# A change to a kernel

A Trainium2 kernel in raw Bass. Each change is traced through the code before it is run; then its result is given, and at the end why.

## The inputs

From the reference program:

~~~python
D_MODEL = 1024
BATCH = 1
SEQ = 256
DEPTH = 4
CHUNK = 64
N_MIXERS = 3
EPS = 1e-6
D_FF = 4 * D_MODEL
MEM_LEN = 256
X_HEADS = 4
X_HEAD_DIM = 256
X_WIDTH = X_HEADS * X_HEAD_DIM
SSM_D_INNER = 2 * D_MODEL
SSM_HEAD_DIM = 64
SSM_HEADS = SSM_D_INNER // SSM_HEAD_DIM
SSM_GROUPS = 8
SSM_HPG = SSM_HEADS // SSM_GROUPS
SSM_STATE = 128
SSM_CONV = 4
SSM_BC = SSM_GROUPS * SSM_STATE
SSM_CONV_DIM = SSM_D_INNER + 2 * SSM_BC
SSM_IN = SSM_D_INNER + SSM_CONV_DIM + SSM_HEADS + X_WIDTH
DIFF_HEADS = 8
DIFF_HEAD_DIM = 64
DIFF_V_DIM = 2 * DIFF_HEAD_DIM
DIFF_QK = DIFF_HEADS * 2 * DIFF_HEAD_DIM
DIFF_WIDTH = DIFF_HEADS * DIFF_V_DIM
DIFF_IN = 2 * DIFF_QK + DIFF_WIDTH + X_WIDTH
Q_BLOCK = 128
SGU_BLOCK = 128
SGU_GROUPS = 8
SGU_WIDTH = D_MODEL
SGU_GROUP_DIM = SGU_WIDTH // SGU_GROUPS
SGU_IN = 2 * SGU_WIDTH + X_WIDTH
N_SSM = (DEPTH + 2) // 3
N_DIFF = (DEPTH + 1) // 3
N_SGU = DEPTH // 3
kernel_name = 'hybrid_streaming_encoder_trunk'
~~~

The reference program's inputs, by name, type and shape:

~~~text
x: float32 [1, 256, 1024]
mem: float32 [1, 256, 1024]
norm_mix: float32 [4, 1024]
norm_ffn: float32 [4, 1024]
mem_norm: float32 [1024]
w_mem_kv: float32 [4, 1024, 2048]
xq_norm: float32 [4, 256]
xk_norm: float32 [4, 256]
w_ff1: float32 [4, 1024, 4096]
w_ff2: float32 [4, 4096, 1024]
w_in_ssm: float32 [2, 1024, 7200]
ssm_conv_w: float32 [2, 4, 4096]
ssm_conv_b: float32 [2, 4096]
ssm_dt_bias: float32 [2, 32]
ssm_a_log: float32 [2, 32]
ssm_d: float32 [2, 32]
ssm_gate_norm: float32 [2, 2048]
w_out_ssm: float32 [2, 3072, 1024]
w_in_diff: float32 [1, 1024, 4096]
diff_q_norm: float32 [1, 64]
diff_k_norm: float32 [1, 64]
diff_lq1: float32 [1, 64]
diff_lk1: float32 [1, 64]
diff_lq2: float32 [1, 64]
diff_lk2: float32 [1, 64]
diff_sub_norm: float32 [1, 128]
w_out_diff: float32 [1, 2048, 1024]
w_in_sgu: float32 [1, 1024, 3072]
sgu_v_norm: float32 [1, 1024]
sgu_w_s: float32 [1, 8, 128, 128]
sgu_b_s: float32 [1, 8, 128]
w_out_sgu: float32 [1, 2048, 1024]
~~~

## The kernel

This version passes the check below. Parts that the changes do not touch are left out, as marked.

~~~python
import math
from contextlib import ExitStack
import numpy as np
import concourse.bass as bass
from concourse import mybir
F32 = mybir.dt.float32
F32R = mybir.dt.float32r
I32 = mybir.dt.int32
ALU = mybir.AluOpType
ACT = mybir.ActivationFunctionType
AX = mybir.AxisListType
P = 128
D, SEQ, DEPTH, DFF = 1024, 256, 4, 4096
MEM = 256
TT = SEQ // P
XH, XD = 4, 256
DIN, SH, SG, SHD, SN, TAPS = 2048, 32, 8, 64, 128, 4
HPG = SH // SG
GW = DIN // SG
BC = SG * SN
XBC = DIN + 2 * BC
# ... lines 22 to 25 left out
UK = 2
UNIT = UK * COLS
RING = 4
AHEAD = 4
KIND = [i % 3 for i in range(DEPTH)]
SSM, DIFF, SGU = 0, 1, 2
# ... lines 32 to 35 left out
PC = {}
# ... lines 37 to 39 left out
    PC[_name] = _n
# ... lines 41 to 44 left out
CN = {"ident": 0, "upto": 128, "after": 256, "dist": 384, "sgu_mask": 384 + 384}
NCN = CN["sgu_mask"] + 128
# ... lines 47 to 58 left out
        self.banks, self.readers = banks, (act, dve)
        self.done = self.act = self.dve = 0
        self.before = []
# ... lines 62 to 71 left out
        self.done = plan.n_jobs
# ... lines 73 to 80 left out
class Plan:
    def __init__(self):
        self.steps, self.units, self.release = [], [], []
        self.n_jobs = self.n_act = self.n_dve = self.n_used = 0
        self.last, self.pair, self.misc = {}, 1, (4, 5, 6, 7)
        self.misc_at = 0
        self.threads, self.parts, self.n = [], {}, {}
# ... lines 88 to 90 left out
    def count(self, what):
        self.n[what] = self.n.get(what, 0) + 1
        return self.n[what]
    def step(self, kind, **kw):
        kw["kind"] = kind
        kw.setdefault("w", len(self.units))
        self.steps.append(kw)
        self.n[kind, "placed"] = self.n.get((kind, "placed"), 0) + 1
        a, d, p = COST.get(kind, (0, 0, 0))
        self.work(a, d, p)
        return kw
# ... lines 102 to 109 left out
        banks = (2 * self.pair, 2 * self.pair + 1)
        self.until(lambda: all(b not in self.last or self.last[b].is_read() for b in banks))
        return Job(self, banks, act, dve)
    def misc_job(self, act, dve, read=True):
        for _ in range(len(self.misc)):
            self.misc_at += 1
            bank = self.misc[self.misc_at % len(self.misc)]
            if bank not in self.last or self.last[bank].is_read():
                break
        job = Job(self, (bank,), act, dve)
        job.finish(self)
        if read:
            job.read_act(self)
            job.read_dve(self)
        return job
# ... lines 125 to 155 left out
    def unit(self, form, src, weight, job, first, last, part, at=None, nf=0, then=None):
# ... lines 157 to 161 left out
        else:
            self.n_used += 1
            self.release.append(("used", self.n_used))
        on = self.low_part_on(u)
        self.lo_on.append(on)
# ... lines 167 to 173 stand in the diff
    def block(self, form, src, weight, col, job, then):
        for n in range(4):
            self.unit(form, src, (weight, n * UK, col), job, n == 0, n == 3, self.parts[src][n], ((2 * n, 2 * n + 1),) * 2,
                      then=then if n == 3 else None)
    def evac(self, job, evac, **kw):
# ... lines 179 to 181 left out
    def turn(self, src, m, dst, hi, lo, gain, ready):
        job = self.misc_job(True, True)
        self.step("turn", src=src, m=m, dst=dst, hi=hi, lo=lo, gain=gain, ready=ready, job=job)
        return job
    def sum_squares(self, src, nb, x_dve=0):
        self.step("ssq", src=src, nb=nb, n=self.count("ssq"), x_dve=x_dve, rms=self.n.get("rms", 0), rms_ffn=self.n.get("rms_ffn", 0))
    def rms(self, what):
        n = self.count("rms")
        self.step("rms", what=what, n=n, ssq=self.n["ssq"])
        return n
# ... lines 192 to 211 stand in the diff
            yield 2
            for m in range(2):
                tj = self.misc_job(True, False)
                self.step("nt_turn", m=m, nt=job.dve, dst=dst, tile=tile + 2 * m, gain=gain, job=tj)
            self.ready[dst, tile // 4] = tj.act
# ... lines 217 to 223 stand in the diff
        return job
    def key(self, i, n):
        self.normed("mem", ("w_mem_kv", i), n * COLS, 2, ("m", self.r_m), "kT", n, ("xk", i))
    def value(self, i, n):
        self.v_act[n] = self.plain("nat", "mem", ("w_mem_kv", i), (2 + n) * COLS, "v", nb=n, r=("m", self.r_m))
# ... lines 229 to 236 left out
        job = self.misc_job(True, True, read=False)
# ... lines 238 to 253 left out
        job = self.misc_job(True, True)
        self.step("x_out", n=n, h=h, pT=pT.act, v=self.v_act[h // 2].act, job=job)
        self.parts["cross", h] = job
    def cross(self, i, spacing):
        for h in range(XH):
            while ("kT", h // 2) not in self.ready or ("qT", h // 2) not in self.ready:
                yield 1
            self.spawn(self.head(i, h))
# ... lines 262 to 278 stand in the diff
            kind, l = KIND[i], count[KIND[i]]
            count[kind] += 1
            self.ready, self.v_act = {}, {}
            (self.ssm, self.diff, self.sgu)[kind](i, l)
            self.ffn(i)
        assert not self.threads
    def x_norm(self, i):
        for nb in range(2):
            self.sum_squares("x", nb, self.x_halves[nb])
        r = self.rms("x")
        n = self.count("xn")
# ... lines 290 to 295 stand in the diff
                yield 1
    def accumulators(self):
        a = Job(self, (2 * self.pair ^ 2, (2 * self.pair ^ 2) + 1), False, True)
        b = Job(self, (2 * self.pair, 2 * self.pair + 1), False, True)
# ... lines 300 to 348 left out
            self.unit("nat", "act", (name, tile, nb * COLS), job, n == 0, last, self.parts[key], at, then=then)
        last = len(order) - 2
# ... lines 351 to 358 left out
    def ffn(self, i):
# ... lines 360 to 374 left out
        def unit(b, k, job, nb, last, then):
            t0 = (4 * b + k) % 24
            self.unit("nat", "act", (("w_ff2", i), 4 * b + k, nb * COLS), job, b == 0 and k == 0, last, None, ((t0, t0 + 1),) * 2,
                      nf=i * nblk + b + 1, then=then)
# ... lines 379 to 392 left out
        assert not self.threads
        what, gain = "store", None
        if i + 1 < DEPTH:
            what, gain = ("scale", i + 1) if KIND[i + 1] == SSM else ("turn", ("norm_mix", 8 * (i + 1)))
# ... lines 397 to 404 stand in the diff
        if i == 0:
            self.step("lam_dot")
        self.until(lambda: len(self.parts["hT"]) == 4)
        self.shared = True
        job = self.misc_job(False, True, read=False)
        job.done = 0
        self.n_jobs -= 1
        self.unit("dt", "hT", ("dt", l, 0), job, True, True, self.parts["hT"][3], then=lambda: self.spawn(self.dt_chain(i, l, job)))
        conv, xs_act, z_act = {}, {}, {}
        self.decay_act = None
        def silu(job, ft):
# ... lines 416 to 422 left out
            if ft < 16:
                yield 1, "xs_turn"
                jobs = [self.misc_job(True, False) for _ in range(TT)]
# ... lines 426 to 441 left out
        def groups():
            yield from prepare(0, 0)
            for g in range(SG):
                n = l * SG + g
                yield 1, "ssd_a"
# ... lines 447 to 463 stand in the diff
                while g // 2 not in z_act:
                    yield 1
                self.step("ssd_o", g=g, n=n, h_act=jobs["H"].act, z_act=z_act[g // 2], job=self.misc_job(False, True))
                self.spawn(square(g), 1)
# ... lines 468 to 482 left out
        for what, k in (("bc", 16), ("bc", 24), ("xs", 0), ("z", 0), ("xs", 1), ("bc", 20), ("z", 1), ("bc", 28), ("q", 0), ("xs", 2), ("z", 2),
                        ("xs", 3), ("q", 1), ("z", 3), ("v", 0), ("v", 1)):
# ... lines 485 to 511 left out
        job = self.misc_job(True, False)
# ... lines 513 to 544 left out
        def heads():
            for h in range(DH):
                while ("dq", h // 4) not in self.ready or ("dk", h // 4) not in self.ready or h // 4 not in dv_act:
                    yield 1
                self.spawn(one(h))
                yield 4
# ... lines 551 to 626 left out
def bass_trunk(nc, A, out):
    plan = Plan()
    steps, NU = plan.steps, len(plan.units)
    ctx = ExitStack()
    with ctx:
        at = [-(-nc.sbuf_base // 64) * 64]
        def sb(name, shape, dt=F32, offset=None):
            size = -(-int(np.prod(shape[1:])) * (2 if dt == mybir.dt.bfloat16 else 4) // 32) * 32
            if offset is None:
                offset = at[0]
                at[0] += size
            return nc.alloc_sbuf_tensor_at(name, shape, dt, offset=offset)
# ... lines 639 to 642 left out
        hT = (sb("hT_hi", [P, 8, SEQ], F32R), sb("hT_lo", [P, 8, SEQ], F32R))
# ... lines 644 to 647 left out
        memT = (sb("memT_hi", [P, 8, MEM], F32R), sb("memT_lo", [P, 8, MEM], F32R))
        kT = sb("kT", [P, 8, MEM])
        v = sb("v", [P, TT, D])
        raw = sb("raw", [P, RING, UNIT])
        w_hi_t = sb("w_hi_t", [P, RING, UNIT], F32R)
        w_lo_t = sb("w_lo_t", [P, RING, UNIT], F32R)
        mix = sb("mix", [P, TT, DIN])
        qT = sb("qT", [P, 8, SEQ])
        consts = sb("consts_sb", [P, NCN])
# ... lines 657 to 663 stand in the diff
        o_s2 = here()
        at[0] += 8192
        xdt = sb("xdt", [P, 2, TT, GW])
        xw = sb("xw", [P, GW])
        hst = xw
        Bn = sb("Bn", [P, P])
        cbm = sb("cbm", [P, TT, P])
# ... lines 671 to 673 left out
        bcT = sb("bcT", [P, 16, SEQ], F32, o_act)
# ... lines 675 to 681 left out
        mv_hi = sb("mv_hi", [P, TT, HPG * P], F32R, o_s2)
        mv_lo = [sb("mv_lo0", [P, HPG * P], F32R, o_act + 22 * SEQ * 4), sb("mv_lo1", [P, HPG * P], F32R, o_act + (24 + 22) * SEQ * 4)]
        E = sb("E", [P, TT, HPG * P], F32, o_s2 + 4096)
# ... lines 685 to 688 left out
        sgain = sb("sgain", [P, D], F32, o_s2)
        o_free = o_rw + RW["lq1"] * 4
        after_r = sb("after_r", [P, P], F32R, o_free)
        adt_hi = sb("adt_hi", [P, 2 * SH], F32R, o_free + P * 4)
        adt_lo = sb("adt_lo", [P, 2 * SH], F32, o_free + P * 4 + 2 * SH * 4)
# ... lines 694 to 703 stand in the diff
        dnb, dsm, drs = stat(8), stat(8), stat(8)
        ssy, r_y = stat(16), stat(16)
        gq8, gx16, gsub, lam, lam2 = stat(1), stat(8), stat(1), stat(2), stat(1)
        expa, decay = stat(32), stat(64)
        dts = [xdt[:, 0, k // 4, 64 * (k % 4):64 * (k % 4) + 64] for k in range(8)]
# ... lines 709 to 712 left out
        ps = ctx.enter_context(nc.psum_tensor("ps", [P, 8, 512], F32))
        def sem(name):
            return ctx.enter_context(nc.semaphore(name))
# ... lines 716 to 718 left out
        job_done, act_free, dve_free = sem("job_done"), sem("act_free"), sem("dve_free")
        ident_in, gain_in, pc_in, consts_in, rows_in, x_in, stored = [sem(n) for n in ("ident_in", "gain_in", "pc_in", "consts_in", "rows_in", "x_in", "stored")]
        mem_in = [sem(f"mem_in{m}") for m in range(4)]
# ... lines 722 to 724 left out
        sumsq, r_new, r_ffn_new, xn_new = sem("sumsq"), sem("r_new"), sem("r_ffn_new"), sem("xn_new")
        red_new, rn_new, pool_chain = sem("red_new"), sem("rn_new"), sem("pool_chain")
        conv_in, conv_out = sem("conv_in"), sem("conv_out")
        dt_abs, dt_exp, adt_new = sem("dt_abs"), sem("dt_exp"), sem("adt_new")
        mv_new, m_new, xdt_new, xw_new, yg_new, yg_sq = [sem(n) for n in ("mv_new", "m_new", "xdt_new", "xw_new", "yg_new", "yg_sq")]
# ... lines 730 to 733 left out
        ready_sems = {"mem_in0": mem_in[0], "mem_in1": mem_in[1], "mem_in2": mem_in[2], "mem_in3": mem_in[3], "xn_new": xn_new, "mix_new": mix_new, "dve_free": dve_free}
        ident = consts[:, CN["ident"]:CN["ident"] + P]
        upto = consts[:, CN["upto"]:CN["upto"] + P]
        after = consts[:, CN["after"]:CN["after"] + P]
        dist = consts[:, CN["dist"]:CN["dist"] + 384]
        sgu_mask = consts[:, CN["sgu_mask"]:CN["sgu_mask"] + P]
        def col(name, k=0):
# ... lines 741 to 746 stand in the diff
            g = step["gain"]
            if g is None:
                return None
            if g[0] == "dsub":
# ... lines 751 to 761 left out
        block = ctx.enter_context(nc.Block())
        @block.sync
        def _(sp):
            half = D // 2
            m_in = A["mem"].rearrange("a (t p) d -> p (a t) d", p=P)
            x_rows = A["x"].rearrange("a (t p) d -> p (a t) d", p=P)
            def mem_part(m):
                c = slice(m * 2 * P, (m + 1) * 2 * P)
# ... lines 770 to 785 stand in the diff
            sp.dma_start(pc[:, g.stop:NPC], A["percol"][:, g.stop:NPC]).then_inc(pc_in, 16)
            sp.dma_start(rw[:, :], A["rows"].partition_broadcast(P)).then_inc(rows_in, 16)
            sp.dma_start(consts[:, P:], A["consts"][:, P:]).then_inc(consts_in, 16)
            for u in range(RING, NU):
                sp.wait_ge(w_lo[plan.lo_on[u - RING]], plan.lo_n[u - RING])
                weights(u)
            x_out = out.rearrange("a (t p) d -> p (a t) d", p=P)
            sp.wait_ge(dve_free, plan.x_halves[0])
            sp.dma_start(x_out[:, :, 0:half], x[:, :, 0:half]).then_inc(stored, 16)
            for t in range(TT):
                sp.wait_ge(tail_added, t + 1)
                sp.dma_start(x_out[:, t, half:D], x[:, t, half:D]).then_inc(stored, 16)
            sp.wait_ge(stored, 48)
        @block.gpsimd
        def _(pool):
            links = [0]
            low = [0]
            def link(ins):
                links[0] += 1
                ins.then_inc(pool_chain, 1)
                pool.wait_ge(pool_chain, links[0])
            def rsqrt(y, total, width):
                n = total.shape[-1]
                m, b = ta[:, 0:n], tb[:, 0:n]
                link(pool.tensor_scalar(m, total, 1.0 / width, EPS, ALU.mult, ALU.add))
                link(pool.tensor_scalar(y.bitcast(I32), m.bitcast(I32), -0.5, RSQRT_SEED, ALU.mult, ALU.add))
                for k in range(3):
                    link(pool.tensor_tensor(b, m, y, ALU.mult))
                    link(pool.tensor_tensor(b, b, y, ALU.mult))
                    link(pool.tensor_scalar(b, b, -0.5, 1.5, ALU.mult, ALU.add))
                    ins = pool.tensor_tensor(y, y, b, ALU.mult)
                    if k < 2:
                        link(ins)
                return ins
            def over(a, groups, width):
                return a.unsqueeze(2).to_broadcast([P, groups, width])
            def heads(a, n=HPG):
                return a.rearrange("p (h c) -> p h c", h=n)
# ... lines 824 to 833 left out
            for s in steps:
                k = s["kind"]
                lo_to(s["w"] + AHEAD if k == "mm" else s["w"] + AHEAD - 1)
                if k == "rms":
# ... lines 838 to 850 stand in the diff
                    if g == 0:
                        pool.wait_ge(consts_in, 16)
                        pool.wait_ge(rows_in, 16)
                        pool.wait_ge(setup_done, 2)
# ... lines 855 to 859 left out
                    else:
                        pool.wait_ge(job_done, s["done"])
# ... lines 862 to 866 left out
                    ins.then_inc(mv_new, 1)
# ... lines 868 to 876 left out
                elif k == "group_r":
                    pool.wait_ge({"yg_sq": yg_sq, "act_free": act_free, "sg_red": sg_red}[s["squares"][0]], s["squares"][1])
                    a, n = s["first"], s["count"]
                    rsqrt(r_y[:, a:a + n], ssy[:, a:a + n], {SSM: GW, DIFF: 2 * DHD, SGU: SGW}[s["what"]]).then_inc(gr_new, 1)
            lo_to(NU)
        @block.tensor
        def _(pe):
            def banks_free(job):
                for b in job.before:
                    if b.act:
                        pe.wait_ge(act_free, b.act)
                    if b.dve:
                        pe.wait_ge(dve_free, b.dve)
# ... lines 890 to 893 left out
            for s in steps:
# ... lines 895 to 937 left out
                elif k == "turn":
# ... lines 939 to 941 left out
                    for f in range(2):
                        for t in range(TT):
                            mm = pe.transpose(ps[:, b, f * SEQ + t * P:f * SEQ + (t + 1) * P], src[:, t, (2 * m + f) * P:(2 * m + f + 1) * P], ident)
                    mm.then_inc(job_done, 1)
                elif k == "nt_turn":
                    banks_free(s["job"])
                    pe.wait_ge(dve_free, s["nt"])
                    m, b = s["m"], s["job"].banks[0]
                    for f in range(2):
                        for t in range(TT):
                            mm = pe.transpose(ps[:, b, f * SEQ + t * P:f * SEQ + (t + 1) * P], nt[:, t, (2 * m + f) * P:(2 * m + f + 1) * P], ident)
                    mm.then_inc(job_done, 1)
                elif k == "dt_turn":
                    banks_free(s["job"])
                    pe.wait_ge(dve_free, s["dtT"])
                    for t in range(TT):
                        mm = pe.transpose(ps[:, s["job"].banks[0], t * SH:(t + 1) * SH], dtT[0:SH, t * P:(t + 1) * P], ident[0:SH, 0:SH])
                    mm.then_inc(job_done, 1)
                elif k == "decay":
# ... lines 961 to 965 left out
                    pe.matmul(ps[:, b, SH:2 * SH], upto, adt[:, SH:2 * SH], start=True, stop=True).then_inc(job_done, 1)
                elif k == "xs_turn":
                    pe.wait_ge(conv_out, s["conv"])
                    for t, job in enumerate(s["jobs"]):
                        banks_free(job)
                        for f in range(4):
                            mm = pe.transpose(ps[:, job.banks[0], f * P:(f + 1) * P], xsT[:, f, t * P:(t + 1) * P], ident)
# ... lines 973 to 992 stand in the diff
                    pe.wait_ge(xw_new, n + 1)
                    pe.wait_ge(act_free, s["bn"])
                    pe.matmul(ps[:, jobs["H"].banks[0], 0:GW], Bn[:, :], xw[:, :], start=True, stop=True).then_inc(job_done, 1)
                    for b in range(TT):
                        job = jobs["Y", b]
                        banks_free(job)
                        pe.wait_ge(m_new, 2 * n + b + 1)
                        for h in range(HPG):
                            c0 = h * P - (h % 2) * SHD
                            mm = pe.matmul(ps[:, job.banks[0], c0:c0 + P], E[:, b, h * P:(h + 1) * P],
                                           xdt[:, g % 2, b, (h // 2) * P:(h // 2 + 1) * P], start=True, stop=True, skip_group_check=True)
                        mm.then_inc(job_done, 1)
                elif k == "ssd_o":
# ... lines 1006 to 1008 left out
                    pe.matmul(ps[:, job.banks[0], 0:GW], bcT[:, 8 + g, P:2 * P], hst[:, :], start=True, stop=True).then_inc(job_done, 1)
                elif k == "d_score":
                    h = s["h"]
                    pe.wait_ge(act_free, s["qk"])
                    for m, job in enumerate(s["jobs"]):
# ... lines 1014 to 1016 left out
                        pe.matmul(ps[:, job.banks[0], P:P + SEQ], dqT[r, h, P:2 * P], dkT[r, h, :], start=True, stop=True,
                                  skip_group_check=True).then_inc(job_done, 1)
                elif k == "d_turn":
# ... lines 1020 to 1025 left out
                    pe.transpose(ps[:, b, 2 * P:3 * P], a[:, 2 * P:3 * P], ident).then_inc(job_done, 1)
# ... lines 1027 to 1054 left out
                elif k == "x_turn":
# ... lines 1056 to 1062 left out
                    mm.then_inc(job_done, 1)
                elif k == "x_out":
# ... lines 1065 to 1068 left out
                    for c in range(2):
                        for mt in range(2):
                            e0 = s["h"] * XD + c * P
                            mm = pe.matmul(ps[:, s["job"].banks[0], c * SEQ:(c + 1) * SEQ], v[:, mt, e0:e0 + P],
                                           pT[:, mt * SEQ:(mt + 1) * SEQ], start=mt == 0, stop=mt == 1, skip_group_check=True)
                    mm.then_inc(job_done, 1)
        @block.scalar
        def _(act):
            links = [0]
            cast = [0]
            def link(ins):
                links[0] += 1
                ins.then_inc(act_chain, 1)
                act.wait_ge(act_chain, links[0])
            def cast_to(n):
                while cast[0] < min(n, NU):
# ... lines 1085 to 1089 left out
                        act.wait_ge(w_lo[plan.lo_on[u - RING]], plan.lo_n[u - RING])
                    act.activation(w_hi_t[:, u % RING, :], raw[:, u % RING, :], ACT.Copy).then_inc(w_hi, 1)
                    cast[0] += 1
            def scale_of(s):
                if not s["r"]:
# ... lines 1095 to 1100 stand in the diff
            act.wait_ge(act_chain, links[0])
            act.wait_ge(gain_in, 16)
            for s in steps:
                k = s["kind"]
                cast_to(s["w"] + AHEAD if k == "mm" else s["w"] + AHEAD - 1)
                if k == "setup":
                    act.wait_ge(pc_in, 32)
                elif k == "sgu_load":
                    act.wait_ge(ff_lo, s["nf"])
                    act.dma_start(wsT[:, :, :], A["sgu_wT"]).then_inc(sg_in, 16)
                    act.dma_start(sgain[:, :], A["sgu_gain"].partition_broadcast(P)).then_inc(sg_in, 16)
                elif k == "lam":
                    act.wait_ge(setup_done, 2)
                    act.activation(lam, lam, ACT.Exp).then_inc(expa_done, 1)
                elif k == "expa":
                    act.wait_ge(rows_in, 16)
                    act.activation(expa[:, :], rw[:, RW["a_log"] + SH * s["l"]:RW["a_log"] + SH * (s["l"] + 1)], ACT.Exp).then_inc(expa_done, 1)
                elif k == "ssq":
                    sums = ss_mem if s["src"] == "mem" else ss_x
                    if s["src"] == "mem":
                        act.wait_ge(mem_in[2 * s["nb"]], 16)
                        act.wait_ge(mem_in[2 * s["nb"] + 1], 16)
                    else:
                        act.wait_ge(x_in, 16)
                        if s["rms"] > 1:
                            act.wait_ge(r_new, s["rms"])
                        act.wait_ge(r_ffn_new, s["rms_ffn"])
                        if s["x_dve"]:
                            act.wait_ge(dve_free, s["x_dve"])
# ... lines 1130 to 1136 left out
                elif k == "turn":
                    job, hi, g = s["job"], T[s["dst"]][0], gains(s)
                    b = job.banks[0]
                    act.wait_ge(job_done, job.done)
# ... lines 1141 to 1143 left out
                elif k == "nt_turn":
                    dst = {"kT": kT, "qT": qT, "dq": dqT, "dk": dkT}[s["dst"]]
                    act.wait_ge(job_done, s["job"].done)
                    if s["dst"] == "qT":
                        i = s["gain"][1]
                        for f in range(2):
                            ins = act.activation(dst[:, s["tile"] + f, :], ps[:, s["job"].banks[0], f * SEQ:(f + 1) * SEQ], ACT.Copy,
                                                 scale=gx16[:, 2 * i + f:2 * i + f + 1])
                    else:
                        ins = act.activation(dst[:, s["tile"]:s["tile"] + 2, :].rearrange("p a b -> p (a b)"), ps[:, s["job"].banks[0], :], ACT.Copy,
                                             scale=gq8 if s["dst"] == "dq" else 1.0)
# ... lines 1155 to 1170 stand in the diff
                    c = slice(s["nb"] * COLS, (s["nb"] + 1) * COLS)
                    dst = {"v": v, "dv": dv, "z": mix, "gelu": mix}[e]
                    f = {"v": ACT.Copy, "dv": ACT.Copy, "z": ACT.Silu, "gelu": ACT.Gelu}[e]
                    scale = scale_of(s) if e != "z" else lambda t: 1.0
                    act.wait_ge(job_done, job.done)
# ... lines 1176 to 1178 left out
                elif k == "conv":
                    job, h = s["job"], s["half"]
                    dst = xsT if s["ft"] < 16 else bcT[:, s["ft"] - 16:s["ft"] - 12, :]
                    act.wait_ge(job_done, job.done)
# ... lines 1183 to 1187 left out
                elif k == "silu":
                    dst = xsT[:, :, :] if s["ft"] < 16 else bcT[:, s["ft"] - 16:s["ft"] - 12, :]
                    act.wait_ge(dve_free, s["dve"])
                    act.activation(dst, dst, ACT.Silu).then_inc(conv_out, 1)
                elif k == "dt_turn":
                    act.wait_ge(dt_abs, s["n"])
                    act.activation(dts[1], dts[0], ACT.Exp, scale=-1.0).then_inc(dt_exp, 1)
                elif k == "decay":
                    act.wait_ge(job_done, s["job"].done)
                    act.activation(decay[:, :], ps[:, s["job"].banks[0], 0:2 * SH], ACT.Exp).then_inc(act_free, 1)
                elif k == "xs_turn":
                    for t, job in enumerate(s["jobs"]):
# ... lines 1200 to 1211 stand in the diff
                    act.activation(hst[:, :], ps[:, job.banks[0], 0:GW], ACT.Copy).then_inc(act_free, 1)
                elif k == "yg_square":
                    act.wait_ge(yg_new, s["n"] + 1)
                    for t in range(TT):
                        ins = act.activation(junk[:, 0:GW], mix[:, t, s["g"] * GW:(s["g"] + 1) * GW], ACT.Square,
# ... lines 1217 to 1236 left out
                elif k == "d_turn":
                    act.wait_ge(job_done, s["job"].done)
                    act.activation(daT[:, :], ps[:, s["job"].banks[0], 0:384], ACT.Copy).then_inc(act_free, 1)
                elif k == "d_av":
                    h, job = s["h"], s["job"]
                    act.wait_ge(job_done, job.done)
# ... lines 1243 to 1287 left out
        def _(dve):
            links = [0]
            def link(ins):
                links[0] += 1
                ins.then_inc(dve_chain, 1)
                dve.wait_ge(dve_chain, links[0])
            def over(a, groups, width):
                return a.unsqueeze(2).to_broadcast([P, groups, width])
            def heads(a, n=HPG):
                return a.rearrange("p (h c) -> p h c", h=n)
# ... lines 1298 to 1307 left out
            for s in steps:
# ... lines 1309 to 1365 left out
                elif k == "conv":
# ... lines 1367 to 1379 left out
                    if h:
                        ins.then_inc(dve_free, 1)
                elif k == "dt":
                    dve.wait_ge(job_done, s["job"].done)
                    dve.tensor_copy(dtT[0:SH, :], ps[0:SH, s["job"].banks[0], 0:SEQ]).then_inc(dve_free, 1)
                elif k == "dt_turn":
                    dve.wait_ge(rows_in, 16)
                    dve.wait_ge(job_done, s["job"].done)
                    raw_dt, acc, big = dts[0], dts[5], dts[6]
                    bias = rw[:, RW["dt_bias"] + SH * s["l"]:RW["dt_bias"] + SH * (s["l"] + 1)].unsqueeze(1).to_broadcast([P, TT, SH])
                    dve.tensor_tensor(heads(acc, TT), heads(ps[:, s["job"].banks[0], 0:2 * SH], TT), bias, ALU.add).then_inc(dve_free, 1)
                    dve.wait_ge(dve_free, s["job"].dve)
                    link(dve.tensor_scalar(big, acc, 0.0, None, ALU.max))
                    dve.scalar_tensor_tensor(out=raw_dt, in0=acc, scalar=-1.0, in1=acc, op0=ALU.mult, op1=ALU.max).then_inc(dt_abs, 1)
                elif k == "dt_soft":
# ... lines 1395 to 1403 left out
                    link(dve.scalar_tensor_tensor(out=acc, in0=acc, scalar=1.0, in1=z, op0=ALU.add, op1=ALU.mult))
                    link(dve.scalar_tensor_tensor(out=dt_v, in0=acc, scalar=2.0, in1=big, op0=ALU.mult, op1=ALU.add))
                    dve.wait_ge(expa_done, s["expa"])
                    ea = expa[:, :].unsqueeze(1).to_broadcast([P, TT, SH])
                    dve.scalar_tensor_tensor(out=heads(adt, TT), in0=heads(dt_v, TT), scalar=-1.0, in1=ea, op0=ALU.mult, op1=ALU.mult)\
# ... lines 1409 to 1418 stand in the diff
                    dve.wait_ge(xdt_new, s["n"] + 1)
# ... lines 1420 to 1426 stand in the diff
                            .then_inc(m_new, 1)
                elif k == "ssd_b":
                    g, jobs = s["g"], s["jobs"]
                    for b in range(TT):
                        c = xs[:, b, g * GW:(g + 1) * GW]
                        job = jobs["Y", b]
                        dve.wait_ge(job_done, job.done)
                        y = ps[:, job.banks[0], :].rearrange("p (h c) -> p h c", h=HPG)[:, :, 0:SHD]
                        dve.tensor_tensor(heads(c), y, heads(c), ALU.add).then_inc(dve_free, 1)
                        dve.wait_ge(dve_free, job.dve)
                elif k == "ssd_o":
                    g, job = s["g"], s["job"]
                    dve.wait_ge(job_done, job.done)
                    dve.tensor_tensor(heads(yo[:, :]), heads(ps[:, job.banks[0], 0:GW]),
                                      over(decay[:, SH + HPG * g:SH + HPG * (g + 1)], HPG, SHD), ALU.mult).then_inc(dve_free, 1)
                    dve.wait_ge(dve_free, job.dve)
# ... lines 1443 to 1516 left out
                    dve.tensor_reduce(xnb[:, q:q + 2], ps[:, s["job"].banks[0], :].rearrange("p (t m) -> p t m", t=TT), AX.X, ALU.max,
                                      negate=True).then_inc(dve_free, 1)
# ... lines 1519 to 1532 left out
                    dve.tensor_tensor(act_lo[:, t0:t0 + 2, :].rearrange("p a b -> p (a b)"), ps[:, s["job"].banks[0], :],
                                      act_hi[:, t0:t0 + 2, :].rearrange("p a b -> p (a b)").bitcast(F32), ALU.subtract).then_inc(dve_free, 1)
# ... lines 1535 to 1544 left out
                    dve.tensor_tensor(act_lo[:, t0:t0 + 4, :].rearrange("p a b -> p (a b)"), rf[s["nf"] % 2][:, :],
                                      act_hi[:, t0:t0 + 4, :].rearrange("p a b -> p (a b)").bitcast(F32), ALU.subtract).then_inc(ff_lo, 1)
# ... lines 1547 to 1576 left out
    at = CN["dist"]
# ... lines 1578 to 1587 left out
    units = Plan().units
# ... lines 1589 to 1595 left out
    percol = np.concatenate(
        [columns(a[n]) for n in ("norm_mix", "norm_ffn", "mem_norm", "xq_norm", "xk_norm", "ssm_conv_w", "ssm_conv_b", "ssm_gate_norm")]
        + [columns(np.concatenate([a[n], a[n]], axis=1)) for n in ("diff_q_norm", "diff_k_norm")]
        + [columns(a["diff_sub_norm"]), columns(a["sgu_b_s"])], axis=1)
# ... lines 1600 to 1611 left out
~~~

## The check

Each version is built for the chip and then run in the instruction-level simulator with its race detector on. The run must end, and the outputs must be finite and agree with the reference within bounds. A version can fail by a data race, a semaphore race, a deadlock, NaN or inf, wrong values, a read of memory that it has not written, or a refusal by the build. The simulator fills memory that was never written with NaN and refuses most reads of bytes that still belong to an earlier tile.

## Change 1, to the kernel above

~~~diff
--- before.py
+++ after.py
@@ -167,7 +167,8 @@
         self.n_lo[on] += 1
         self.lo_n.append(self.n_lo[on])
         self.work(1.06, 1.23 * on, 2.88 if form == "feat" else 2.72)
-        self.step("mm", w=u, u=u, form=form, src=src, job=job, first=first, last=last, part=part, at=at, nf=nf)
+        w = {0: 1 - AHEAD, 1: 2 - AHEAD, 2: 3 - AHEAD, 3: 2}.get(u, u)
+        self.step("mm", w=w, u=u, form=form, src=src, job=job, first=first, last=last, part=part, at=at, nf=nf)
         if then:
             then()
         self.tick()
@@ -192,20 +193,26 @@
     def rms_ffn(self):
         n = self.count("rms_ffn")
         self.step("rms_ffn", n=n, ssq=self.n["ssq"])
+    def first_key(self, job):
+        for nb in range(2):
+            self.sum_squares("mem", nb)
+            self.steps[-1]["w"] = 3
+        assert self.rms("mem") == self.r_m
+        self.row_norm(job, 2, ("m", self.r_m), "kT", 0, ("xk", 0))
     def row_norm(self, job, groups, r, dst, tile, gain):
         while self.turning in self.threads:
             self.turning[0] = 0
             self.advance(self.turning, early=True)
         job.read_act(self)
-        self.step("norm_sq", job=job, groups=groups, r=r)
+        self.step("norm_sq", job=job, groups=groups)
         def rest():
             n = self.count("norm_r")
             if groups != 2:
                 self.step("norm_red", job=job, groups=groups, n=self.count("norm_red"))
-                self.step("norm_r", job=job, groups=groups, n=n, red=self.n["norm_red"])
+                self.step("norm_r", job=job, groups=groups, n=n, r=r, red=self.n["norm_red"])
                 yield 3
             else:
-                self.step("norm_r", job=job, groups=groups, n=n, red=0)
+                self.step("norm_r", job=job, groups=groups, n=n, r=r, red=0)
                 yield 2
             job.read_dve(self)
             self.step("norm_mul", job=job, groups=groups, r=r, n=n)
@@ -217,7 +224,8 @@
         self.turning = self.spawn(rest())
     def normed(self, src, weight, col, groups, r, dst, n, gain):
         job = self.stream_job(True, True)
-        self.block("nat", src, weight, col, job, lambda: self.row_norm(job, groups, r, dst, 4 * n, gain))
+        first = not self.units
+        self.block("nat", src, weight, col, job, lambda: self.first_key(job) if first else self.row_norm(job, groups, r, dst, 4 * n, gain))
     def plain(self, form, src, weight, col, evac, **kw):
         job = self.stream_job(True, False)
         self.block(form, src, weight, col, job, lambda: self.evac(job, evac, **kw))
@@ -262,17 +270,25 @@
             yield spacing
     def build(self):
         self.turning, self.ready, self.v_act, self.x_halves = None, {}, {}, (0, 0)
-        self.parts["mem"] = []
-        for m in range(4):
-            self.parts["mem"].append(self.turn("mem", m, "memT", (2 * m, 2 * m + 1), (2 * m, 2 * m + 1), ("mem_norm", 2 * m), (f"mem_in{m}", 16)))
-            self.steps[-1]["w"] = m - AHEAD + 1
-        self.step("setup")
-        for nb in range(2):
-            self.sum_squares("mem", nb)
-        self.r_m = self.rms("mem")
+        self.parts["mem"], self.parts["hT"] = [], []
         def start():
+            for m in range(4):
+                self.parts["mem"].append(self.turn("mem", m, "memT", (2 * m, 2 * m + 1), (2 * m, 2 * m + 1), ("mem_norm", 2 * m), (f"mem_in{m}", 16)))
+                self.steps[-1]["w"] = m - AHEAD + 1
+                if m < 3:
+                    yield 1
+            for nb in range(2):
+                self.sum_squares("x", nb)
+                self.steps[-1]["w"] = 1
+            r = self.rms("x")
+            yield 1
+            self.step("setup")
+            yield 1
+            n = self.count("xn")
+            self.step("xn", n=n, rms=r)
             yield 2
-            yield from self.x_norm(0)
+            yield from self.x_turns(0, n)
+        self.r_m = 2
         self.spawn(start())
         count = {SSM: 0, DIFF: 0, SGU: 0}
         for i in range(DEPTH):
@@ -290,6 +306,8 @@
         yield 2
         self.step("xn", n=n, rms=r)
         yield 2
+        yield from self.x_turns(i, n)
+    def x_turns(self, i, n):
         for m in range(4):
             self.parts["hT"].append(self.turn("xn", m, "hT", (2 * m, 2 * m + 1), (2 * m, 2 * m + 1), ("norm_mix", 8 * i + 2 * m), ("xn_new", n)))
             if m % 2:
@@ -397,8 +415,6 @@
         self.into_x(acc[0], acc[1], (lambda *s: unit(nblk - 1, 0, *s), lambda *s: unit(nblk - 1, 2, *s)), what, gain, True)
     def ssm(self, i, l):
         w = ("w_in_ssm", l)
-        if i == 0:
-            self.parts["hT"] = []
         self.key(i, 0)
         self.key(i, 1)
         self.step("expa", l=l, n=self.count("expa"))
@@ -447,17 +463,16 @@
                 while g not in ready or 16 + g // 4 * 4 not in conv or 24 + g // 4 * 4 not in conv:
                     yield 1
                 jobs = {}
-                for b in range(TT):
-                    jobs["S", b] = self.misc_job(True, False)
-                    jobs["C", b] = self.misc_job(False, True)
-                jobs["B"] = self.misc_job(True, False)
+                jobs["S", 0] = self.misc_job(True, False)
+                jobs["CB"] = self.misc_job(True, True)
+                jobs["S", 1] = self.misc_job(True, False)
                 self.step("ssd_a", g=g, l=l, n=n, conv=max(conv[16 + g // 4 * 4], conv[24 + g // 4 * 4]), jobs=jobs)
                 if g + 1 < SG:
                     self.spawn(prepare(g + 1, jobs["S", 1].done), 1)
                 yield 1, "ssd_m"
                 self.step("ssd_m", g=g, n=n, jobs=jobs, decay=self.decay_act)
                 yield 2, "ssd_b"
-                bn = jobs["B"].act
+                bn = jobs["CB"].act
                 jobs = {q: self.misc_job(q == "H", q != "H") for q in ("H", ("Y", 0), ("Y", 1))}
                 self.step("ssd_b", g=g, n=n, bn=bn, jobs=jobs)
                 yield 1, "ssd_o"
@@ -657,7 +672,7 @@
         pc = sb("percol_sb", [P, NPC])
         o_rw = here()
         rw = sb("rows_sb", [P, NRW])
-        st = sb("stats", [P, 268])
+        st = sb("stats", [P, 272])
         nt = sb("nt", [P, TT, COLS])
         o_s1 = here()
         at[0] += 4096
@@ -694,10 +709,10 @@
         cur = [0]
         def stat(n):
             cur[0] += n
-            assert cur[0] <= 268
+            assert cur[0] <= 272
             return st[:, cur[0] - n:cur[0]]
         ss_mem, ss_x, ss, ss_f = stat(4), stat(4), stat(2), stat(2)
-        r_m, r_x, r_ff = stat(2), stat(2), stat(2)
+        r_m, r_x, r_ff, r_m2, r_x2 = stat(2), stat(2), stat(2), stat(2), stat(2)
         ta, tb = stat(16), stat(16)
         ssn, r_nt = stat(16), stat(16)
         xnb, xsum, xrs = stat(4), stat(4), stat(2)
@@ -741,6 +756,7 @@
             return pc[:, PC[name] + k:PC[name] + k + 1]
         def src_view(name):
             return {"mem": mix[:, :, D:2 * D], "xn": mix[:, :, 0:D], "x": x[:, :, :], "mix": mix[:, :, :]}[name]
+        mem_cols = slice(PC["mem_norm"], PC["mem_norm"] + 8)
         T = {"memT": memT, "hT": hT, "act": actT}
         R = {"m": r_m, "x": r_x}
         def gains(step):
@@ -770,16 +786,11 @@
                 sp.dma_start(mix[:, :, D + c.start:D + c.stop], m_in[:, :, c]).then_inc(mem_in[m], 16)
             def weights(u):
                 sp.dma_start(raw[:, u % RING, :], A["wstream"][u]).then_inc(raw_in[u % RING], 16)
-            g = slice(PC["mem_norm"], PC["mem_norm"] + 8)
-            mem_part(0)
-            sp.dma_start(consts[:, 0:P], A["consts"][:, 0:P]).then_inc(ident_in, 16)
-            sp.dma_start(pc[:, g], A["percol"][:, g]).then_inc(gain_in, 16)
-            weights(0)
-            mem_part(1)
-            weights(1)
-            mem_part(2)
+            g = mem_cols
+            for m in range(3):
+                mem_part(m)
+                weights(m)
             mem_part(3)
-            weights(2)
             sp.dma_start(x[:, :, :], x_rows).then_inc(x_in, 16)
             weights(3)
             sp.dma_start(pc[:, 0:g.start], A["percol"][:, 0:g.start]).then_inc(pc_in, 16)
@@ -838,13 +849,20 @@
                     pool.wait_ge(sumsq, s["ssq"])
                     parts = (ss_mem if s["what"] == "mem" else ss_x).rearrange("p (t n) -> p t n", t=TT)
                     link(pool.tensor_tensor(ss, parts[:, :, 0], parts[:, :, 1], ALU.add))
-                    rsqrt({"mem": r_m, "x": r_x}[s["what"]], ss, D).then_inc(r_new, 1)
+                    y, y2 = {"mem": (r_m, r_m2), "x": (r_x, r_x2)}[s["what"]]
+                    rsqrt(y, ss, D).then_inc(r_new, 1)
+                    pool.wait_ge(r_new, s["n"])
+                    link(pool.tensor_tensor(y2, y, y, ALU.mult))
                 elif k == "norm_r":
                     n = TT * s["groups"] if s["groups"] != 2 else 4
                     if s["red"]:
                         pool.wait_ge(red_new, s["red"])
                     else:
                         pool.wait_ge(act_free, s["job"].act)
+                    if s["r"]:
+                        y2 = {"m": r_m2, "x": r_x2}[s["r"][0]]
+                        total = heads(ssn[:, 0:n], TT)
+                        link(pool.tensor_tensor(total, total, over(y2, TT, n // TT), ALU.mult))
                     rsqrt(r_nt[:, 0:n], ssn[:, 0:n], COLS // s["groups"]).then_inc(rn_new, 1)
                 elif k == "ssd_prep":
                     g = s["g"]
@@ -973,20 +991,23 @@
                         mm.then_inc(job_done, 1)
                 elif k == "ssd_a":
                     g, n = s["g"], s["n"]
-                    for b in range(TT):
-                        job = s["jobs"]["S", b]
+                    jobs = s["jobs"]
+                    def decays(b):
+                        job = jobs["S", b]
                         banks_free(job)
-                        pe.wait_ge(mv_new, n + 1)
-                        pe.matmul(ps[:, job.banks[0], :], after_r[:, :], mv_hi[:, b, :], start=True, stop=False)
-                        pe.matmul(ps[:, job.banks[0], :], after_r[:, :], mv_lo[b][:, :], start=False, stop=True).then_inc(job_done, 1)
-                        job = s["jobs"]["C", b]
-                        banks_free(job)
-                        pe.wait_ge(conv_out, s["conv"])
-                        tok = slice(b * P, (b + 1) * P)
-                        pe.matmul(ps[:, job.banks[0], 0:P], bcT[:, g, tok], bcT[:, 8 + g, tok], start=True, stop=True).then_inc(job_done, 1)
-                    job = s["jobs"]["B"]
-                    banks_free(job)
-                    pe.transpose(ps[:, job.banks[0], 0:P], bcT[:, g, 0:P], ident).then_inc(job_done, 1)
+                        o = ps[:, job.banks[0], :]
+                        pe.matmul(o, after_r[:, :], mv_hi[:, b, :], start=True, stop=False)
+                        pe.matmul(o, after_r[:, :], mv_lo[b][:, :], start=False, stop=True).then_inc(job_done, 1)
+                    pe.wait_ge(mv_new, n + 1)
+                    decays(0)
+                    banks_free(jobs["CB"])
+                    pe.wait_ge(conv_out, s["conv"])
+                    b = jobs["CB"].banks[0]
+                    for t in range(TT):
+                        tok = slice(t * P, (t + 1) * P)
+                        pe.matmul(ps[:, b, tok], bcT[:, g, tok], bcT[:, 8 + g, tok], start=True, stop=True, skip_group_check=True)
+                    pe.transpose(ps[:, b, 2 * P:3 * P], bcT[:, g, 0:P], ident).then_inc(job_done, 1)
+                    decays(1)
                 elif k == "ssd_b":
                     g, n, jobs = s["g"], s["n"], s["jobs"]
                     banks_free(jobs["H"])
@@ -1095,6 +1116,8 @@
                     return lambda t: 1.0
                 act.wait_ge(r_new, s["r"][1])
                 return lambda t: R[s["r"][0]][:, t:t + 1]
+            act.dma_start(consts[:, 0:P], A["consts"][:, 0:P]).then_inc(ident_in, 16)
+            act.dma_start(pc[:, mem_cols], A["percol"][:, mem_cols]).then_inc(gain_in, 16)
             act.wait_ge(ident_in, 16)
             act.activation(junk[:, 0:P], ident, ACT.Copy).then_inc(act_chain, 1)
             links[0] += 1
@@ -1155,16 +1178,15 @@
                     ins.then_inc(act_free, 1)
                 elif k == "norm_sq":
                     job = s["job"]
-                    scale = scale_of(s)
                     act.wait_ge(job_done, job.done)
                     for t in range(TT):
                         if s["groups"] == 2:
                             for q in range(2):
                                 c = slice(q * SEQ, (q + 1) * SEQ)
-                                ins = act.activation(nt[:, t, c], ps[:, job.banks[t], c], ACT.Square, scale=scale(t),
+                                ins = act.activation(nt[:, t, c], ps[:, job.banks[t], c], ACT.Square,
                                                      accum_out=ssn[:, 2 * t + q:2 * t + q + 1])
                         else:
-                            ins = act.activation(nt[:, t, :], ps[:, job.banks[t], :], ACT.Square, scale=scale(t))
+                            ins = act.activation(nt[:, t, :], ps[:, job.banks[t], :], ACT.Square)
                     ins.then_inc(act_free, 1)
                 elif k == "evac":
                     job, e = s["job"], s["evac"]
@@ -1200,12 +1222,13 @@
                         act.wait_ge(job_done, job.done)
                         act.activation(xs[:, t, s["k"] * COLS:(s["k"] + 1) * COLS], ps[:, job.banks[0], :], ACT.Copy).then_inc(act_free, 1)
                 elif k == "ssd_a":
-                    for b in range(TT):
-                        job = s["jobs"]["S", b]
-                        act.wait_ge(job_done, job.done)
-                        act.activation(E[:, b, :], ps[:, job.banks[0], :], ACT.Exp).then_inc(act_free, 1)
-                    act.wait_ge(job_done, s["jobs"]["B"].done)
-                    act.activation(Bn[:, :], ps[:, s["jobs"]["B"].banks[0], 0:P], ACT.Copy).then_inc(act_free, 1)
+                    jobs = s["jobs"]
+                    act.wait_ge(job_done, jobs["S", 0].done)
+                    act.activation(E[:, 0, :], ps[:, jobs["S", 0].banks[0], :], ACT.Exp).then_inc(act_free, 1)
+                    act.wait_ge(job_done, jobs["CB"].done)
+                    act.activation(Bn[:, :], ps[:, jobs["CB"].banks[0], 2 * P:3 * P], ACT.Copy).then_inc(act_free, 1)
+                    act.wait_ge(job_done, jobs["S", 1].done)
+                    act.activation(E[:, 1, :], ps[:, jobs["S", 1].banks[0], :], ACT.Exp).then_inc(act_free, 1)
                 elif k == "ssd_b":
                     job = s["jobs"]["H"]
                     act.wait_ge(job_done, job.done)
@@ -1409,10 +1432,10 @@
                         .then_inc(adt_new, 1)
                     dve.wait_ge(adt_new, s["n"])
                 elif k == "ssd_a":
-                    for b in range(TT):
-                        jc = s["jobs"]["C", b]
-                        dve.wait_ge(job_done, jc.done)
-                        dve.tensor_tensor(cbm[:, b, :], ps[:, jc.banks[0], 0:P], upto, ALU.mult).then_inc(dve_free, 1)
+                    jc = s["jobs"]["CB"]
+                    dve.wait_ge(job_done, jc.done)
+                    dve.tensor_tensor(cbm[:, :, :], ps[:, jc.banks[0], 0:2 * P].rearrange("p (t c) -> p t c", t=TT),
+                                      upto.unsqueeze(1).to_broadcast([P, TT, P]), ALU.mult).then_inc(dve_free, 1)
                 elif k == "ssd_m":
                     g = s["g"]
                     dve.wait_ge(act_free, s["decay"])
@@ -1420,7 +1443,7 @@
                     dve.tensor_tensor(heads(xw[:, :]), heads(xdt[:, g % 2, 0, :]), over(decay[:, HPG * g:HPG * (g + 1)], HPG, SHD), ALU.mult)\
                         .then_inc(xw_new, 1)
                     for b in range(TT):
-                        jc, js = s["jobs"]["C", b], s["jobs"]["S", b]
+                        jc, js = s["jobs"]["CB"], s["jobs"]["S", b]
                         dve.wait_ge(dve_free, jc.dve)
                         dve.wait_ge(act_free, js.act)
                         dve.tensor_tensor(heads(E[:, b, :]), heads(E[:, b, :]), cbm[:, b, :].unsqueeze(1).to_broadcast([P, HPG, P]), ALU.mult)\
~~~

### Trace

1. Hunks in order.
- `unit`: the `w` of mm steps 0..3 becomes -3, -2, -1, 2; this paces `cast_to`/`lo_to`.
- `first_key` is new; `r` moves from `norm_sq` to `norm_r`.
- `normed`: the first block calls `first_key`.
- `build`: mem turns and setup move into thread `start`, where x squares, rms "x" and xn are now written out; `r_m = 2`; `x_turns` is split off; the reset of `parts["hT"]` moves.
- `groups`: five PSUM jobs become three: ("S",0), "CB" (act and dve), ("S",1).
- `st` grows 268 to 272 for `r_m2`, `r_x2`.
- SP order changes; the `ident_in` and `gain_in` DMAs move to the ACT queue.
- Pool: `rms` writes `y2`; `norm_r` scales `ssn` by `y2`.
- PE `ssd_a`: two matmuls and one transpose go into the single CB bank.
- ACT: `norm_sq` loses `scale`; `ssd_a` reads `Bn` from the CB bank.
- DVE: `ssd_a` reads the CB bank in one instruction; `ssd_m` waits on CB.

2. Job numbering in `ssd_a`. `misc_job` calls `job.finish`, then `read_act`, `read_dve`, in creation order S0, CB, S1. With `job_done` at J before the step, the `done` values are J+1, J+2, J+3. PE increments in `decays(0)`, the CB transpose, `decays(1)`: the same order. ACT increments `act_free` for `E[:, 0]`, `Bn`, `E[:, 1]`: again S0, CB, S1. DVE increments `dve_free` once, for CB, its only job here. The counts agree for g = 0, a middle g and g = 7, since each trip adds 3, 3 and 1.

3. Written bits in the CB bank. PE writes `ps[:, b, 0:128]` and `ps[:, b, 128:256]` with `start=True, stop=True`, then transposes into columns 256:384. The Trainium skill, page "PSUM — Partial Sum Buffer", states that a first matmul clears bits over the bank but leaves data. Nothing accumulates here, so all three blocks keep their values, and 384 fp32 columns fit the 512 of a bank. MATMULs complete in program order by the same page, so the increment on the transpose covers both matmuls.

4. The two readers of the CB bank. ACT:
`act.wait_ge(job_done, jobs["CB"].done)` then `act.activation(Bn[:, :], ps[:, jobs["CB"].banks[0], 2 * P:3 * P], ACT.Copy)`.
DVE:
`dve.wait_ge(job_done, jc.done)` then `dve.tensor_tensor(cbm[:, :, :], ps[:, jc.banks[0], 0:2 * P]..., upto..., ALU.mult)`.
Both cover partitions 0..127, so all four quadrants of bank b (one of 4..7). Does anything order one read against the other?
- ACT before its read waits only on `job_done` J+1 and J+2. Neither value comes from DVE.
- DVE before its read waits only on `job_done` J+2. Its wait `dve.wait_ge(act_free, js.act)` comes later, in `ssd_m`.
- PE between them adds nothing: both readers are released by the one increment J+2.
Earlier waits on either engine refer to earlier jobs and cannot order a read that follows J+2. The two reads are therefore unordered, from l = 0, g = 0 onward, on each of the 16 trips (2 SSM layers, 8 groups).

5. Is read against read on disjoint columns a conflict? The same skill page states that two engines on one bank and quadrant collide, ScalarE read with VectorE read included, whether they touch the same bytes or disjoint columns, and that colliding readers mostly get wrong data. Columns 0:256 against 256:384 give no protection. The old code gave C to DVE alone and B to ACT alone, in separate jobs. In the printed old code, `dt_turn`, `decay` and `ssd_o` also have one reader each. The DVE halves of other two-reader jobs (among them `turn`, `x_out`, `norm_mul`) lie in lines left out; `x_out` subtracts `act_hi`, which needs ACT's result first. The CB job has no such data link. This is a PSUM bank conflict that nothing orders.

6. Reuse of `cbm` and `Bn`. DVE writes `cbm` for n+1 after its own `ssd_m` reads for n. Between them `ssd_b` holds `dve.wait_ge(dve_free, job.dve)` on later DVE instructions; the DVE queue is strict FIFO, and this closes the reuse as before. ACT writes `Bn` for n+1 after `job_done` J+2, which PE raises after its `H` matmul of n that read `Bn`; matmul order closes it. `E[:, b]` for n+1 is written after `job_done` values that follow the `Y` matmuls of n. PE's `pe.wait_ge(act_free, s["bn"])` now names `CB.act`, the `Bn` copy.

7. Start-up order. `spawn`, `advance` and `tick` are left out, so the exact interleave is not derivable. If one `yield 1` is one unit, turn m precedes unit m, which `self.parts[src][n]` needs. Cast pacing: turn 0 has w = -3, `cast_to(0)`; mm 0 `cast_to(1)`; turn 1 `cast_to(1)`; mm 1 `cast_to(2)`; mm 2 `cast_to(3)`; x squares with w = 1 `cast_to(4)`; mm 3 `cast_to(6)`. Casts 4 and 5 wait on `w_lo` of units 0 and 1 and on slots that mm 0 and 1 free; these come earlier on every engine, so no cycle appears in the printed lines. SP issues weights 0..3 and `x` without waits.

8. Semaphore counts at the start. rms "x" is n = 1 with `ssq` = 2; rms "mem" is n = 2 with `ssq` = 4, matching `r_m = 2` if step 7's order holds. `if s["rms"] > 1` is skipped for the first x squares (rms = 0), with `ss_x` not yet read. For later x squares, rms ≥ 2 and the wait applies. The ACT DMAs are issued ahead of `act.wait_ge(ident_in, 16)` and `act.wait_ge(gain_in, 16)`, each a full count of one DMA.

9. Pool additions. `pool.wait_ge(r_new, s["n"])` orders `y2 = y*y` after the last `rsqrt` instruction, and `link` orders the later read of `y2`. In `norm_r` the in-place multiply on `ssn` follows `act_free` or `red_new` and is linked before `rsqrt`. Shapes: n = 4 gives `heads` [P, 2, 2] against `over(y2, 2, 2)`; `ssn` index 2t+q puts t outermost, matching `y2[:, t]`. Who writes `r_m2` first? rms "mem" in `first_key`, placed before `row_norm`. `r_x2` comes from rms n = 1. All operands are SBUF, legal for GpSimd. Arithmetic: the sum of (r·p)² equals r² times the sum of p², so values hold.

10. Could the next `norm_sq` on ACT write `ssn` while Pool still multiplies it? `row_norm` first drains the previous `turning` thread, so ACT passes an `nt_turn` wait on `job_done`, behind PE's wait on `dve_free` for `norm_mul`. That step's wait on `rn_new` is left out; it uses `r_nt`, which follows the linked multiply.

11. Space and operands. Visible stats sum: old 12+6+32+32+10+24+32+20+96 = 264, plus lines left out within 268; four more columns fit 272. The row grows from 1072 bytes (rounded 1088) to 1088: no growth. The DVE `cbm` instruction has one PSUM input and one broadcast SBUF input, which is legal.

12. Weighing. The start-up rework rests partly on unseen plan code and shows no fault in the printed lines. The finding of steps 4 and 5 is structural: ACT's `Bn` copy and DVE's `cbm` multiply read one bank after the same `job_done` value with no order between them, on every schedule. It is first met at `ssd_a` of layer 0, group 0. The forecast is a data race reported as a PSUM bank conflict; a pass would need the detector to ignore read against read in one bank.

Verdict before the run: it fails with a data race (chance of passing: 27 in 100).

### Result

The version failed with a data race.

~~~text
PsumBankConflict: PSUM bank conflict (core 0): Activation READ(ps) and the earlier DVE READ(ps) both use PSUM bank 7, partitions 0-31, and nothing orders them: the earlier instruction is DVE instruction #114 and engine Activation is only synchronized with DVE instructions through #110.
Prior Instruction I-19782 : DVE TensorTensor wait:S[job_done]>=25 out=[dt.float32@cbm_71_set:[[256, 128], [1, 256]]] in=[dt.float32@ps_set+3584:[[4096, 128], [1, 256]], dt.float32@consts_sb_63_set+128:[[896, 128], [0, 2], [1, 128]]] op=AluOpType.mult  update:S[dve_free]++1
Current Instruction I-16079 : ACT Activation wait:S[job_done]>=25 out=[dt.float32@Bn_70_set:[[128, 128], [1, 128]]] in=[dt.float32@ps_set+3840:[[4096, 128], [1, 128]], 0, 1, 0] func=ActivationFunctionType.Copy  update:S[act_free]++1
~~~

## Trying a fix

Steps 4 and 5 of the trace found this fault. The DVE TensorTensor (#114) writing `cbm` and the Activation Copy writing `Bn` both wait only for `job_done` >= 25 and read bank 7, with DVE synchronized through #110. One reader must wait for the other; DVE does so here, since `ssd_m` already waits on a later `act_free` count.

~~~diff
--- before.py
+++ after.py
@@ -1435,4 +1435,5 @@
                     jc = s["jobs"]["CB"]
                     dve.wait_ge(job_done, jc.done)
+                    dve.wait_ge(act_free, jc.act)
                     dve.tensor_tensor(cbm[:, :, :], ps[:, jc.banks[0], 0:2 * P].rearrange("p (t c) -> p t c", t=TT),
                                       upto.unsqueeze(1).to_broadcast([P, TT, P]), ALU.mult).then_inc(dve_free, 1)
~~~

`jc.act` is the count that the `Bn` copy brings `act_free` to, and PE's `bn` wait uses the same number, so DVE reads the CB bank only after ACT has finished with it. ACT's body of `ssd_a` waits only on PE, so the new wait closes no cycle in the printed lines. No semaphore count or memory changes. The main risk is a second fault, hidden so far, in later groups or in the left-out plan code. Chance of passing: 84 in 100.

The patched version passed the check.

The run confirms that `dve.wait_ge(act_free, jc.act)` cures the fault, with the shared bank kept, in the simulator (the patched version was not run on a chip). It gives up the overlap of DVE's multiply with ACT's first exp and `Bn` copy. The cause's "with DVE synchronized through #110" should say that Activation is synchronized with DVE through #110; "One reader must wait for the other" is too narrow, since separate banks also serve.

## Why change 1 failed

The deciding rule comes from the Trainium skill, page "PSUM — Partial Sum Buffer": two engines may not use one bank and quadrant at once, read against read and disjoint columns included. Before the change, each of these reads had a one-reader job of its own.

A chip could be harmed too (not run): by that page, overlapping reads raise `PSUM_COLLISION` and mostly return wrong data.

The trace in hindsight. The trace's forecast was right, and steps 4 and 5 decided it. Step 5 puts the DVE half of `x_out` in lines left out, but the subtract of `act_hi` that is likely meant is printed; its wait, its `t0` line and its `elif` are not. The list there also omits the two-reader job of the printed `job = self.misc_job(True, True, read=False)`. Step 11 miscounts: `gq8, gx16, gsub, lam, lam2` take 1+8+1+2+1 = 13 columns, not 20, so the visible sum is 257, not 264; whether 272 is enough rested on left-out lines, and the assert in `stat` held in the build. Steps 7, 8 and 10 rested on left-out plan code and waits, step 7 on a guess about `yield 1`. The patched version leaves the start-up, Pool and `norm_sq` edits unchanged, so those doubts are closed in the simulator, not on a chip. The doubt in step 12 is settled: the detector counts read against read.

To carry over. When PSUM jobs are merged into one bank to save banks, list the engines that read it: if ScalarE and VectorE both read it and no chain of waits orders the two reads, as when both are released by one producer increment, disjoint columns do not separate them. Either one read must be ordered after the other, directly or through another engine, or the two must use different banks or different quadrants of one bank.
